# A change to a kernel

A Trainium2 kernel in Tile. Each change is traced through the code before it is run; then its result is given, and at the end why.

## The inputs

From the reference program:

~~~python
D_MODEL = 1024
BATCH = 1
SEQ = 256
DEPTH = 2
GRID_W = 64
CTX_LEN = 256
EPS = 1e-6
HA = 4
DKA = 128
DVA = 128
CONV_K = 3
CHUNK_A = 64
HB = 4
DKB = 64
DVB = 128
GATE_RANK = 16
GATE_NORM = 16.0
CHUNK_B = 16
HC = 4
DKC = 64
DVC = 128
Q_BLOCK = 128
ROPE_THETA = 10000.0
D_FF = 2816
N_EXPERTS = 8
TOP_K = 2
N_DENSE = (DEPTH + 1) // 2
N_MOE = DEPTH // 2
CONV_CH = 2 * HA * DKA + HA * DVA
IN_SIZES = (HA * DKA, HA * DKA, HA * DVA, HA * DVA, 2 * HA, 2 * HA,
            HB * DKB, HB * DKB, HB * DVB, HB * DVB, 2 * GATE_RANK,
            2 * HC * DKC, 2 * HC * DKC, HC * DVC,
            3 * D_MODEL)
IN_COLS = sum(IN_SIZES)
kernel_name = 'hybrid_deltanet_gla_diffattn_moe_dit'
_drawn_inputs = setup_inputs
def setup_inputs(seed: int = 0) -> dict:
    key = jax.random.key(seed)
    ks = iter(jax.random.split(key, 40))
    f32 = jnp.float32
    def nrm(shape, scale):
        return jax.random.normal(next(ks), shape, f32) * scale
    def gain(shape):
        return 1.0 + nrm(shape, 0.02)
    dt = jnp.exp(jax.random.uniform(next(ks), (DEPTH, 2, HA), f32, math.log(1e-3), math.log(1e-1)))
    return {
        'x': nrm((BATCH, SEQ, D_MODEL), 1.0),
        'c': nrm((BATCH, D_MODEL), 1.0),
        'ctx': nrm((BATCH, CTX_LEN, D_MODEL), 1.0),
        'c_ctx': nrm((D_MODEL,), 1.0),
        'w_mod': nrm((DEPTH, D_MODEL, 6 * D_MODEL), 0.5 * D_MODEL ** -0.5),
        'b_mod': nrm((DEPTH, 6 * D_MODEL), 0.01),
        'norm1_g': gain((DEPTH, D_MODEL)),
        'norm2_g': gain((DEPTH, D_MODEL)),
        'w_in': nrm((DEPTH, D_MODEL, IN_COLS), D_MODEL ** -0.5),
        'conv_a': nrm((DEPTH, CONV_K, CONV_CH), CONV_K ** -0.5),
        'a_log': jnp.log(jax.random.uniform(next(ks), (DEPTH, 2, HA), f32, 1.0, 16.0)),
        'dt_bias': dt + jnp.log(-jnp.expm1(-dt)),
        'gn_a': gain((DEPTH, DVA)),
        'w_gate2': nrm((DEPTH, 2, GATE_RANK, HB * DKB), GATE_RANK ** -0.5),
        'b_gate': nrm((DEPTH, 2, HB * DKB), 0.1),
        'gn_b': gain((DEPTH, DVB)),
        'lam_c': nrm((DEPTH, 4, DKC), 0.1),
        'gn_c': gain((DEPTH, DVC)),
        'w_o_a': nrm((DEPTH, HA * DVA, D_MODEL), (HA * DVA) ** -0.5),
        'w_o_b': nrm((DEPTH, HB * DVB, D_MODEL), (HB * DVB) ** -0.5),
        'w_o_c': nrm((DEPTH, HC * DVC, D_MODEL), (HC * DVC) ** -0.5),
        'w_out': nrm((DEPTH, D_MODEL, D_MODEL), D_MODEL ** -0.5),
        'ffn_w1': nrm((N_DENSE, D_MODEL, D_FF), D_MODEL ** -0.5),
        'ffn_w3': nrm((N_DENSE, D_MODEL, D_FF), D_MODEL ** -0.5),
        'ffn_w2': nrm((N_DENSE, D_FF, D_MODEL), D_FF ** -0.5),
        'router_w': nrm((N_MOE, D_MODEL, N_EXPERTS), D_MODEL ** -0.5),
        'moe_w1': nrm((N_MOE, N_EXPERTS, D_MODEL, D_FF), D_MODEL ** -0.5),
        'moe_w3': nrm((N_MOE, N_EXPERTS, D_MODEL, D_FF), D_MODEL ** -0.5),
        'moe_w2': nrm((N_MOE, N_EXPERTS, D_FF, D_MODEL), D_FF ** -0.5),
        'final_g': gain((D_MODEL,)),
    }
def setup_inputs(seed=0):
    import zlib
    import numpy as np
    out = dict(_drawn_inputs(seed))
    spreads = {}
    factors = {'norm1_g': 4.164,
     'norm2_g': 8.078,
     'gn_a': 6.517,
     'b_gate': 3.369,
     'gn_b': 5.965,
     'gn_c': 47.56,
     'final_g': 8.472}
    for name, (base, spread) in spreads.items():
        noise = np.random.default_rng([zlib.crc32(name.encode()), seed]).standard_normal(out[name].shape)
        drawn = base * np.exp(spread * noise) if base else spread * noise
        out[name] = __import__('jax').numpy.asarray(drawn.astype(out[name].dtype))
    for name, factor in factors.items():
        out[name] = (out[name] * factor).astype(out[name].dtype)
    return out
~~~

## The kernel

This version passes the check below. Parts that the changes do not touch are left out, as marked.

~~~python
import math
from contextlib import ExitStack
import numpy as np
import concourse.bass as bass
import concourse.tile as tile
from concourse import mybir
F32 = mybir.dt.float32
F32R = mybir.dt.float32r
U8 = mybir.dt.uint8
I32 = mybir.dt.int32
AF = mybir.ActivationFunctionType
OP = mybir.AluOpType
AX = mybir.AxisListType
DM = 1024
NT = 512
EPS = 1e-6
LEVELS = (64, 32, 16, 8, 4, 2, 1)
N_CH, N_SM, N_SD = 14, 8, 4
MOE_RAW = (1, 0, 0, 1, 0, 0)
MOE_PART = (1, 1, 1, 0)
def _fm(a, k):
    return a.reshape(k, 128, a.shape[-1]).transpose(1, 0, 2)
def _rows(v):
    return np.broadcast_to(v.reshape(1, -1), (128, v.size))
PAR = {}
def _par_cols():
    o = 0
    sizes = [("cc", 16), ("fin", 8), ("rout", 64)]
    for l in range(2):
        sizes += [(f"bmod{l}", 48), (f"n1{l}", 8), (f"n2{l}", 8), (f"conv{l}", 36), (f"gna{l}", 1),
                  (f"gnb{l}", 1), (f"gnc{l}", 1), (f"alog{l}", 8), (f"dtb{l}", 8), (f"lam{l}", 4)]
    for n, s in sizes:
        PAR[n] = (o, o + s)
        o += s
    return o
PAR_W = _par_cols()
CST = {}
for _i, (_n, _s) in enumerate([("ident", 128), ("tri0", 128), ("tri1", 128), ("neg0", 128),
                               ("neg1", 128), ("perm", 128), ("iota", 128), ("cos", 256), ("sin", 256), ("e8", 8)]):
    _o = max([v[1] for v in CST.values()], default=0)
    CST[_n] = (_o, _o + _s)
CST_W = max(v[1] for v in CST.values())
def _constants():
    t = np.arange(128)[:, None]
    x = np.arange(128)[None, :]
    c = np.zeros((128, CST_W), np.float32)
    def put(n, v):
        a, b = CST[n]
        c[:v.shape[0], a:b] = v
# ... lines 50 to 84 left out
    w[1] = w[0][:, ::-1, ::-1]
    wl = w.transpose(2, 0, 1, 3).reshape(128, 2, 1152)
    dm = (np.arange(128) % 32 >= 16)
    mk = np.zeros((128, 2 * 7 * 64 + 4), np.float32)
    mk[:, :896] = m.transpose(2, 0, 1, 3).reshape(128, 896)
    mk[:, 896] = dm
    return c, np.ascontiguousarray(wl), mk
UNITS = ([(0, i) for i in range(2)] + [(512, i) for i in range(2)] + [(1024, i) for i in range(2)]
         + [(1536, i) for i in range(2)] + [(2064, 0), (2320, 0)] + [(3088, 0), (3088, 1)]
         + [(3632, 0), (3632, 1), (4144, 0), (4144, 1)] + [(2576, 0), (2576, 1)] + [(4656, 0), (4656, 1)]
         + [(5168 + 1024 * j, n) for n in range(4) for j in range(3)])
U_QA, U_KA, U_VA, U_ZA, U_QB, U_KB, U_RB, U_QC, U_KC, U_VB, U_VC, U_G = 0, 2, 4, 6, 8, 9, 10, 12, 14, 16, 18, 20
def _pack(i):
# ... lines 98 to 102 left out
    def put(n, v):
        p, q = PAR[n]
        par[:, p:q] = v.reshape(128, q - p)
# ... lines 106 to 120 left out
    a["bg"] = np.stack([_rows(i["b_gate"][l]) for l in range(2)])
    a["cst"], a["wl"], a["mk"] = _constants()
    w2 = np.zeros((32, 2, 2, 256), f)
    for l in range(2):
        for d in range(2):
            w2[d * 16:(d + 1) * 16, l, d] = i["w_gate2"][l, d]
    a["w2g"] = w2.reshape(32, 1024)
    a["wmod"] = np.ascontiguousarray(i["w_mod"].reshape(2, 8, 128, 24, 256).transpose(0, 3, 2, 1, 4)).reshape(2, 24, 128, 2048)
    win = np.empty((2, 32, 128, 8, 256), f)
# ... lines 130 to 156 left out
class Prog:
    def __init__(self, tc, I, out, es, dbg=None, stop=None):
        self.tc, self.nc, self.I, self.out, self.dbg, self.stop = tc, tc.nc, I, out, dbg, stop
        self.cp = es.enter_context(tc.tile_pool(name="cst", bufs=1))
        self.st = es.enter_context(tc.tile_pool(name="stream", bufs=1))
        self.wk = es.enter_context(tc.tile_pool(name="work", bufs=1))
        self.pp = es.enter_context(tc.tile_pool(name="psum", bufs=1, space=bass.MemoryType.PSUM))
    def ch(self, shape, name, dt=F32):
        return self.wk.tile([128] + shape, dt, name=name, tag="c", bufs=N_CH)
    def sm(self, shape, name, dt=F32):
        return self.wk.tile([128] + shape, dt, name=name, tag="s", bufs=N_SM)
    def sd(self, shape, name, dt=F32):
        return self.wk.tile([128] + shape, dt, name=name, tag="d", bufs=N_SD)
    def ti(self, shape, name, dt=F32):
        return self.wk.tile([128] + shape, dt, name=name, tag="t", bufs=9)
    def pm(self, shape=(512,), name="pm"):
        return self.pp.tile([128] + list(shape), F32, name=name, tag="mm", bufs=3)
    def pq(self, shape=(512,), name="pq"):
        return self.pp.tile([128] + list(shape), F32, name=name, tag="q", bufs=5)
    def con(self, shape, name, dt=F32):
        return self.cp.tile(shape, dt, name=name, bufs=1)
    def dump(self, name, ap):
        if self.dbg is not None and name in self.dbg:
            self.nc.sync.dma_start(self.dbg[name], ap)
    def load(self, src, shape, tag="raw"):
        n = shape[0]
        if tag == "raw":
            r = self.st.tile([128] + shape, F32, name="raw", tag="raw", bufs=2)
        else:
            r = self.ch(shape, "rawc")
        self.nc.sync.dma_start(r, src.rearrange("p (a b) -> p a b", a=n))
        return r
    def part(self, v):
        nc = self.nc
        h = self.st.tile(list(v.shape), F32R, name="whi", tag="hi", bufs=3)
        l = self.st.tile(list(v.shape), F32R, name="wlo", tag="lo", bufs=3)
        nc.scalar.copy(h, v)
        nc.vector.tensor_sub(l, v, h.bitcast(F32))
        return h, l
    def split(self, hi, lo, src, n_src=None):
        self.nc.scalar.copy(hi, src)
        self.nc.vector.tensor_sub(lo, src, hi.bitcast(F32))
    def mm3(self, p, wh, wl, ah, al, first, last):
        mm = self.nc.tensor.matmul
        mm(p, wh, ah, start=first, stop=False)
        mm(p, wh, al, start=False, stop=False)
        mm(p, wl, ah, start=False, stop=last)
    def setup(self):
        nc, I = self.nc, self.I
        par = self.con([128, PAR_W], "par")
        nc.sync.dma_start(par[:, :PAR["bmod1"][0]], I["par"][:, :PAR["bmod1"][0]])
        self.P = lambda n: par[:, PAR[n][0]:PAR[n][1]]
        cst = self.con([128, CST_W], "cstt")
        nc.sync.dma_start(cst, I["cst"])
        self.C = lambda n: cst[:, CST[n][0]:CST[n][1]]
        self.par = par
        ones = self.con([128, 128], "ones")
        nc.vector.memset(ones, 1.0)
        self.ones = ones
        cb = self.con([128, 4], "cb")
        for k, v in enumerate((EPS, math.log(128 ** -0.5), 1.0, 0.0)):
            nc.vector.memset(cb[:, k:k + 1], v)
        self.eps, self.lnq, self.one, self.zero = (cb[:, k:k + 1] for k in range(4))
        cs = self.con([128, 8, 2], "cs")
        nc.scalar.activation(cs, self.P("cc").rearrange("p (k c) -> p k c", c=2), AF.Silu)
        self.cs = cs
        self.exp_tables()
        self.mod = [self.con([128, 48, 2], f"mod{l}") for l in range(2)]
        self.A = {}
    def setup2(self):
        nc, I = self.nc, self.I
        nc.sync.dma_start(self.par[:, PAR["bmod1"][0]:], I["par"][:, PAR["bmod1"][0]:])
        mk = self.con([128, 900], "mk", U8)
        r = self.st.tile([128, 900], F32, name="raw", tag="raw", bufs=2)
        nc.sync.dma_start(r, I["mk"])
        nc.vector.tensor_copy(mk, r)
        self.mask = mk[:, :896].rearrange("p (d l i) -> p d l i", d=2, l=7)
        self.dmask = mk[:, 896:897]
        wl = self.con([128, 2, 1152], "wlr", F32R)
        for d in range(2):
            r = self.st.tile([128, 1152], F32, name="raw", tag="raw", bufs=2)
            nc.sync.dma_start(r, I["wl"][:, d])
            nc.scalar.copy(wl[:, d], r)
        self.wl = wl
        w2 = self.con([32, 1024], "w2t")
        nc.sync.dma_start(w2, I["w2g"])
        self.w2 = w2
        self.nlam = []
        for l in range(2):
            lam = self.P(f"lam{l}").rearrange("p (a b) -> p a b", a=2)
            t = self.ti([2], "lamt")
            nc.vector.tensor_mul(t, lam[:, :, 0], lam[:, :, 1])
            q = self.pq((2,))
            nc.tensor.matmul(q, self.ones, t, start=True, stop=True)
            s = self.ti([2], "lams")
            nc.scalar.activation(s, q, AF.Exp)
            nl = self.con([128, 1], f"nlam{l}")
            li = 0.8 - 0.6 * math.exp(-0.3 * l)
            nc.vector.tensor_sub(nl, s[:, 1:2], s[:, 0:1])
            nc.vector.tensor_scalar(nl, nl, -li, None, op0=OP.add)
            self.nlam.append(nl)
            g = self.con([128, 1], f"gnc{l}")
            nc.vector.tensor_scalar(g, self.P(f"gnc{l}"), 1.0 - li, None, op0=OP.mult)
            self.A["gnc", l] = g
    def mod_unit(self, l, u):
        nc = self.nc
        w = self.load(self.I["wmod"][l, u], [8, 256])
        p = self.pm()
        for k in range(8):
            nc.tensor.matmul(p[:2, :256], self.cs[:, k], w[:, k], start=k == 0, stop=k == 7)
        r = self.wk.tile([128, 256], F32, name="modr", tag="mr", bufs=2)
        nc.scalar.copy(r[:2], p[:2, :256])
        q = self.pm()
        for a in range(2):
            nc.tensor.transpose(q[:, 2 * a:2 * a + 2], r[:2, a * 128:(a + 1) * 128], self.C("ident")[:2, :2])
        b = self.P(f"bmod{l}")[:, 2 * u:2 * u + 2]
        nc.vector.tensor_add(self.mod[l][:, 2 * u:2 * u + 2, :], q[:, :4].rearrange("p (a b) -> p a b", a=2),
                             b[:, :, None].to_broadcast([128, 2, 2]))
    def mod_a(self, l, i):
        nc = self.nc
        a = self.con([128, 8, 2], f"A{l}{i}")
        s = (1 if i == 1 else 4) * 8
        nc.vector.scalar_tensor_tensor(a, self.mod[l][:, s:s + 8], 1.0,
                                       self.P(f"n{i}{l}")[:, :, None].to_broadcast([128, 8, 2]),
                                       op0=OP.add, op1=OP.mult)
        self.A[l, i] = a
    def exp_tables(self):
        self.tc.keep_in_program_order(self.nc.scalar.preload_act_table_set("natural_log_exp_and_others"))
    def sigmoid(self, dst, x):
        nc = self.nc
        nc.scalar.activation(dst, x, AF.Exp, scale=-1.0)
        nc.scalar.activation(dst, dst, AF.Ln, bias=self.one)
        nc.scalar.activation(dst, dst, AF.Exp, scale=-1.0)
    def rstd(self, ps, n, scale, bias=None):
        nc = self.nc
        t = self.sd([512], "rs")
        nc.scalar.activation(t[:, :n], ps, AF.Ln, bias=self.eps, scale=scale)
        nc.scalar.activation(t[:, :n], t[:, :n], AF.Exp, bias=self.zero if bias is None else bias, scale=-0.5)
        return t
    def norm_stats(self, x):
        nc = self.nc
        p = self.pq()
        for k in range(0, 8, 2):
            sq = self.sd([2, 256], "sq")
            nc.scalar.activation(sq, x[:, k:k + 2], AF.Square)
            for a in range(2):
                nc.tensor.matmul(p[:, :256], self.ones, sq[:, a], start=k + a == 0, stop=k + a == 7)
        return self.rstd(p[:, :256], 256, 1.0 / DM)
    def norm_mod(self, l, i, x, c0):
        nc = self.nc
        A = self.A[l, i]
        s = 0 if i == 1 else 24
        B = self.mod[l][:, s:s + 8]
        n = 512 - c0
        per = 2048 // n
        HH, HL = [], []
        for H, nm in ((HH, "hh"), (HL, "hl")):
            for j in range(8 // per):
                t = self.ch([per, n], nm, F32R)
                H += [t[:, k] for k in range(per)]
        for (a, b, m) in ((0, 256, 1), (256, 512, 0)):
# ... lines 318 to 331 left out
    def proj(self, l, u, H, c0=0, c1=512):
        hh, hl = H
        w = self.load(self.I["win"][l, u], [8, 256])
        for c in range(2):
            wh, wl = self.part(w[:, :, c * 128:(c + 1) * 128])
            p = self.pm()
            for k in range(8):
                self.mm3(p[:, :c1 - c0], wh[:, k], wl[:, k], hh[k][:, c0:c1], hl[k][:, c0:c1], k == 0, k == 7)
            yield p[:, :c1 - c0]
    def proj_tok(self, l, u, H, dst):
        nc = self.nc
        hh, hl = H
        for c in range(2):
            w = self.load(self.I["win"][l, u + c], [8, 256])
            ws = [self.part(w[:, 4 * j:4 * j + 4]) for j in range(2)]
            for t in range(4):
                p = self.pm()
                s = slice(t * 128, (t + 1) * 128)
                for k in range(8):
                    wh, wl = ws[k // 4]
                    self.mm3(p[:, :256], hh[k][:, s], hl[k][:, s], wh[:, k % 4], wl[:, k % 4], k == 0, k == 7)
                nc.scalar.copy(dst[:, t, c * 256:(c + 1) * 256], p[:, :256])
    def a_proj(self, l, H):
        nc = self.nc
        conv = self.P(f"conv{l}").rearrange("p (c k) -> p c k", k=3)
        T = {}
        for n, u0, c0 in (("k", U_KA, 0), ("v", U_VA, 0), ("q", U_QA, 256 * l)):
            nt = 512 - c0
            T[n] = self.ch([4, nt], n + "T")
            ct = {"q": 0, "k": 4, "v": 8}[n]
            for u in range(2):
                for c, p in enumerate(self.proj(l, u0 + u, H, c0)):
# ... lines 364 to 376 left out
                    if n != "v":
                        sq = self.sd([512], "sq")
                        nc.scalar.activation(sq[:, :nt], d, AF.Square)
                        ps = self.pq()
                        nc.tensor.matmul(ps[:, :nt], self.ones, sq[:, :nt], start=True, stop=True)
                        rs = self.rstd(ps[:, :nt], nt, 1.0, self.lnq if n == "q" else None)
                        nc.vector.tensor_mul(d, d, rs[:, :nt])
        self.T = T
    def small_proj(self, l, H):
        nc = self.nc
        hh, hl = H
        wh, wl = self.part(self.load(self.I["wsm"][l], [8, 48]))
        p = self.pm()
        for k in range(8):
            self.mm3(p[:48], wh[:, k], wl[:, k], hh[k], hl[k], k == 0, k == 7)
        smt = self.con([48, 512], "smt")
        nc.scalar.copy(smt, p[:48])
        self.glr = smt
        q = self.pq((4, 48))
        for t in range(4):
            nc.tensor.transpose(q[:, t], smt[:, t * 128:(t + 1) * 128], self.C("ident")[:48, :48])
        X = self.sm([4, 16], "X")
        nc.vector.tensor_scalar(X[:, :, 0:8], q[:, :, 32:40], -1.0, None, op0=OP.mult)
# ... lines 400 to 411 left out
        D = {n: self.con([128, 2, 4, 4], n) for n in ("beta", "gc", "negc", "bk", "egl")}
# ... lines 413 to 426 left out
    def a_rows(self, d, tt):
        R = self.pq((4, 128), "R")
        for h in range(4):
            self.nc.tensor.transpose(R[:, h], self.D["gc"][:, d, tt, h:h + 1].to_broadcast([128, 128]),
                                     self.C("ident"))
        return R
    def a_prep(self, l):
# ... lines 434 to 442 left out
        for tt in range(4):
# ... lines 444 to 448 left out
        for tt in range(4):
# ... lines 450 to 456 left out
            G = self.pq((4, 128), "G")
            for h in range(4):
                nc.tensor.matmul(G[:, h], T["k"][:, h, cs], T["k"][:, h, cs], start=True, stop=True)
            if out:
                QK = self.pq((4, 128), "QK")
                for h in range(4):
                    nc.tensor.matmul(QK[:, h], T["k"][:, h, cs], T["q"][:, h, qs], start=True, stop=True)
            for d in range(2):
                R = self.a_rows(d, tt)
                E = self.sm([4, 128], "E")
# ... lines 467 to 476 left out
    def a_inv(self, s):
        nc = self.nc
        U = s["U"]
# ... lines 480 to 515 left out
        Q = W1.rearrange("p a i j -> p (a i j)").rearrange("p (d m j) -> p d m j", d=2, m=16)
# ... lines 517 to 526 left out
        for size in (32, 64):
            nm = 512 // size
            for m0 in range(0, 16, nm):
                for d in range(2):
# ... lines 531 to 534 left out
                    V = self.sm([nm, size], "V")
                    rng = []
                    for pr in range(64 // size):
                        r0 = pr * 2 * size
                        lo, hi = slice(r0, r0 + size), slice(r0 + size, r0 + 2 * size)
                        J, K = (lo, hi) if d == 0 else (hi, lo)
# ... lines 541 to 545 left out
                    for J, K, qj in rng:
                        for n, m in enumerate(ms):
                            mm(x[J, n], V[K, n], U[d][K, m, K], start=True, stop=True)
                        nc.vector.tensor_scalar(U[d][J, mv, K], x[J], -1.0, None, op0=OP.mult)
                    if size == 32:
                        J, K, qj = rng[d]
                        y = self.pq((nm, size), "y")
                        for n, m in enumerate(ms):
                            mm(y[K, n], U[d][K, m, K], V[K, n], start=True, stop=True)
                        nc.scalar.activation(Q[K, d, mv, qj], y[K], AF.Copy, scale=-1.0)
    def a_scan(self, l, s):
        nc, D, T = self.nc, self.D, self.T
        t0 = 2 * l
        oT = self.ch([4, 512 - 256 * l], "oTa")
        mm = nc.tensor.matmul
        bc = lambda n, d, tt: D[n][:, d, tt][:, :, None].to_broadcast([128, 4, 128])
        S = [None, None]
        wT = {}
        order = [[0, 1, 2, 3], [1, 0, 3, 2]]
        def wt(i, d):
            tt = order[d][i]
            X = self.sm([4, 128], "Xs")
            nc.vector.tensor_mul(X, s["U"][d][:, 4 * tt:4 * tt + 4], bc("negc", d, tt))
            p = self.pq((4, 128), "w")
            for h in range(4):
                mm(p[:, h], s["k"][:, tt, h], X[:, h], start=True, stop=True)
            wT[d] = self.sm([4, 128], "wT")
            nc.scalar.copy(wT[d], p)
        for i in range(4):
            for d in range(2):
# ... lines 576 to 580 left out
                V = self.pq((4, 128), "V")
# ... lines 582 to 591 left out
                if out:
                    vn = self.sm([4, 128], "vn")
                    nc.vector.tensor_mul(vn, V, bc("beta", d, tt))
                    if i:
                        R = self.a_rows(d, tt)
# ... lines 597 to 604 left out
                    if i % 2 == 0:
                        nc.scalar.copy(oT[:, :, qs], o)
                    else:
                        nc.vector.tensor_add(oT[:, :, qs], oT[:, :, qs], o)
                if i < 3:
                    Sn = self.sm([4, 128], "S")
                    if not i:
                        nc.scalar.copy(Sn, sp)
                    else:
                        for h in range(4):
# ... lines 615 to 618 left out
    def head_out(self, l, oT, gn, H, u, name):
# ... lines 620 to 622 left out
        if l == 0:
            yh = self.ch([4, 512], "yh", F32R)
            yl = self.ch([4, 512], "yl", F32R)
        else:
            y = self.ch([2, 4, 256], "yhl", F32R)
            yh, yl = y[:, 0], y[:, 1]
        for h in range(4):
            o = oT[:, h]
            if u is not None and h % 2 == 0:
                pz = self.proj(l, u + h // 2, H, c0)
            sq = self.sd([512], "sq")
            nc.scalar.activation(sq[:, :n], o, AF.Square)
            ps = self.pm()
            nc.tensor.matmul(ps[:, :n], self.ones, sq[:, :n], start=True, stop=True)
            if u is None:
                rs = self.rstd(ps[:, :n], n, 1.0 / 128)
                nc.vector.scalar_tensor_tensor(o, o, gn, rs[:, :n], op0=OP.mult, op1=OP.mult)
            else:
                pv = next(pz)
                z = self.sd([512], "z")
                nc.scalar.activation(z[:, :n], pv, AF.Exp, scale=-1.0)
                nc.vector.scalar_tensor_tensor(o, o, gn, pv, op0=OP.mult, op1=OP.mult)
# ... lines 645 to 648 left out
                nc.vector.tensor_mul(o, o, z[:, :n])
            self.split(yh[:, h], yl[:, h], o)
        if self.dbg is not None and f"{name}{l}" in self.dbg:
            nc.sync.dma_start(self.dbg[f"{name}{l}"][:, :, c0:512], oT)
        return yh, yl
    def delta(self, l, H):
        self.small_proj(l, H)
        self.a_proj(l, H)
        s = self.a_prep(l)
        self.a_inv(s)
        return self.a_scan(l, s)
    def gla_proj(self, l, H):
        nc = self.nc
        q0 = 256 * l
        qk = self.ch([2, 2, 512], "qkB")
        for n, u, c0, sc in ((0, U_QB, q0, 0.125), (1, U_KB, 0, 1.0)):
            for c, p in enumerate(self.proj(l, u, H, c0)):
                nc.scalar.activation(qk[:, n, c, c0:512], p, AF.Copy, scale=sc)
        vB = self.ch([4, 512], "vB")
        self.proj_tok(l, U_VB, H, vB)
        return qk, vB
    def gla(self, l, H, qkv):
        nc = self.nc
        mm = nc.tensor.matmul
        qk, vB = qkv
        oT = self.ch([4, 512 - 256 * l], "oTb")
        S = [None, None]
        G = {}
        bg = self.con([128, 512], "bg")
        nc.sync.dma_start(bg, self.I["bg"][l])
        def logdecay(tt):
            p = self.pq()
            nc.tensor.matmul(p, self.glr[0:32, tt * 128:(tt + 1) * 128], self.w2[:, l * 512:(l + 1) * 512],
                             start=True, stop=True)
            x = self.sm([512], "gx")
            nc.vector.tensor_add(x, p, bg)
            e = self.sm([512], "ge")
            nc.scalar.activation(e, x, AF.Abs)
            nc.scalar.activation(e, e, AF.Exp, scale=-1.0)
            nc.scalar.activation(e, e, AF.Ln, bias=self.one)
            nc.vector.scalar_tensor_tensor(x, x, 0.0, e, op0=OP.min, op1=OP.subtract)
            self.split(gg[:, tt % 2, 0], gg[:, tt % 2, 1], x)
            G[tt] = gg[:, tt % 2]
        for g in range(2):
            out = l == 0 or g == 1
            gg = self.ch([2, 2, 512], "gg", F32R)
            logdecay(2 * g)
            logdecay(2 * g + 1)
            for i in range(2):
                first = g == 0 and i == 0
                last = g == 1 and i == 1
                for d in range(2):
                    t = i if d == 0 else 1 - i
                    tt = 2 * g + t
                    cs = slice(tt * 128, (tt + 1) * 128)
                    Sn = None if last else self.sm([2, 128], "Sb")
                    q = [qk[:, 0, hp, cs] for hp in range(2)]
                    k = [qk[:, 1, hp, cs] for hp in range(2)]
                    rows = [slice(0, 64), slice(64, 128)]
                    egl = [None, None]
                    kq = self.sm([4, 128], "kq")
                    kt, qe = [kq[:, 0], kq[:, 1]], [kq[:, 2], kq[:, 3]]
                    if out:
                        AT = self.sm([2, 2, 128], "ATb")
                        AT = [AT[:, 0], AT[:, 1]]
# ... lines 714 to 723 left out
                    for j, (c0, c1) in enumerate(((0, 3), (3, 6), (6, 9)) if out else ((0, 2),)):
                        FK, FQ = [None, None], [None, None]
                        for hp in range(2):
                            gs = slice(d * 256 + hp * 128, d * 256 + (hp + 1) * 128)
                            f = self.pq((3, 128), "F")
                            w = self.wl[:, d, c0 * 128:c1 * 128]
                            fv = f[:, :c1 - c0]
                            mm(fv, G[tt][:, 0, gs], w, start=True, stop=False)
                            mm(fv, G[tt][:, 1, gs], w, start=False, stop=True)
                            F = self.sm([3, 128], "Fe")
                            nc.scalar.activation(F[:, :c1 - c0], fv, AF.Exp, scale=1.0 / 16)
                            if j == 0:
                                if not last:
                                    kg = self.sm([128], "kg")
                                    nc.vector.tensor_mul(kg, k[hp], F[:, 1])
                                    tp = self.pq((128,), "tp")
                                    nc.tensor.transpose(tp, kg, self.C("ident"))
                                    nc.scalar.copy(kt[hp], tp)
                                    egl[hp] = self.ti([1], "eglb")
                                    nc.gpsimd.tensor_copy(egl[hp], F[:, 0, 127:128] if d == 0 else F[:, 0, 0:1])
# ... lines 744 to 766 left out
                    if out:
                        for a, r in enumerate(rows):
# ... lines 769 to 775 left out
                            if i == 0:
                                nc.scalar.copy(ov, o)
                            else:
                                nc.vector.tensor_add(ov, ov, o)
                    if not last:
                        sp = self.pq((2, 128), "sp")
                        for hp in range(2):
# ... lines 783 to 785 left out
                            if first:
                                nc.scalar.copy(Sn[:, hp], sp[:, hp])
                            else:
                                nc.vector.scalar_tensor_tensor(Sn[:, hp], S[d][:, hp], egl[hp], sp[:, hp],
# ... lines 790 to 792 left out
    def diff_proj(self, l, H):
        nc = self.nc
        q0 = 256 * l
        mm = nc.tensor.matmul
        T = []
        for n, u0, c0, sc in (("q", U_QC, q0, 0.125), ("k", U_KC, 0, 1.0)):
            t = self.ch([4, 512 - c0], n + "C")
            T.append(t)
            for u in range(2):
                for c, p in enumerate(self.proj(l, u0 + u, H, c0)):
                    h = 2 * u + c
                    if c0 == 0:
                        nc.scalar.activation(t[:, h, 0:256], p[:, 0:256], AF.Copy, scale=sc)
                    raw = self.sd([256], "ra")
                    nc.scalar.activation(raw, p[:, 256 - c0:512 - c0], AF.Copy, scale=sc)
                    pp = self.pm()
                    mm(pp[:, :256], self.C("perm"), raw, start=True, stop=True)
                    r2 = self.sd([256], "rb")
                    nc.vector.tensor_mul(r2, pp[:, :256], self.C("sin"))
                    nc.vector.tensor_mul(raw, raw, self.C("cos"))
# ... lines 813 to 817 left out
    def diff(self, l, H, qkv):
# ... lines 819 to 822 left out
        for qt in range(2 * l, 4):
# ... lines 824 to 826 left out
            for h in range(4):
# ... lines 828 to 845 left out
                PT = self.sm([4, 128], "PT")
# ... lines 847 to 851 left out
    def residual(self, x, k, p, c0, gate):
        nc = self.nc
        for a, b, m in ((0, 256, 1), (256, 512, 0)):
            if a < c0:
                continue
            xv = x[a // 256][:, k]
            nc.vector.scalar_tensor_tensor(xv, p[:, a - c0:b - c0], gate[:, k, m:m + 1], xv, op0=OP.mult, op1=OP.add)
# ... lines 859 to 862 left out
        yh, yl = y
# ... lines 864 to 881 left out
    def wide(self, l, name, dt=F32):
        n = 512 - 256 * l
        per = 2048 // n
        ts = [self.ch([per, n], name, dt) for _ in range(8 // per)]
        return [ts[k // per][:, k % per] for k in range(8)]
    def mix_out(self, l, m, x):
# ... lines 888 to 892 left out
        for pr in range(4):
            w = self.load(self.I["wout"][l, pr], [8, 256])
            for c in range(2):
                wh, wl = self.part(w[:, :, c * 128:(c + 1) * 128])
                p = self.pm()
                for k in range(8):
                    self.mm3(p[:, :n], wh[:, k], wl[:, k], mh[k], ml[k], k == 0, k == 7)
                self.residual(x, 2 * pr + c, p[:, :n], c0, self.mod[l][:, 16:24])
    def ffn(self, x, H):
        nc = self.nc
        hh, hl = H
        for half in range(2):
            mh = [self.ch([4, 512], "fh", F32R) for _ in range(3)]
            ml = [self.ch([4, 512], "fl", F32R) for _ in range(3)]
            for u in range(11):
                w = self.load(self.I["f13"][half * 11 + u], [8, 256])
                ps = []
                for c in range(2):
                    wh, wl = self.part(w[:, :, c * 128:(c + 1) * 128])
                    p = self.pm()
                    for k in range(8):
                        self.mm3(p, wh[:, k], wl[:, k], hh[k], hl[k], k == 0, k == 7)
                    ps.append(p)
                s = self.sm([512], "si")
# ... lines 917 to 919 left out
            for n in range(8):
# ... lines 921 to 923 left out
                for k in range(11):
                    wh, wl = ws[k // 6]
                    self.mm3(p, wh[:, k % 6], wl[:, k % 6], mh[k // 4][:, k % 4], ml[k // 4][:, k % 4], k == 0, k == 10)
                self.residual(x, n, p, 0, self.mod[0][:, 40:48])
    def route(self, H):
        nc = self.nc
        hh, hl = H
        mm = nc.tensor.matmul
        rt = self.sm([2, 8, 8], "rt", F32R)
        self.split(rt[:, 0], rt[:, 1], self.P("rout").rearrange("p (k e) -> p k e", e=8))
# ... lines 934 to 938 left out
        lt = self.sm([256], "lt")
        nc.scalar.copy(lt[:8], p[:8, :256])
        q = self.pq((2, 8))
        for t in range(2):
            nc.tensor.transpose(q[:, t], lt[:8, t * 128:(t + 1) * 128], self.C("ident")[:8, :8])
        R = {n: self.con([128, 2, 8], n) for n in ("lg", "oh1", "oh2", "sel", "gate", "pos")}
        lg = R["lg"]
# ... lines 946 to 949 left out
        e8 = self.C("e8")[:, None].to_broadcast([128, 2, 8])
        for j, oh in enumerate((R["oh1"], R["oh2"])):
            m = mx[:, j]
            nc.vector.tensor_reduce(m, lg, axis=AX.X, op=OP.max)
            nc.vector.tensor_tensor(oh, lg, b8(m), op=OP.is_equal)
            nc.vector.tensor_mul(oh, oh, e8)
            mi = self.ti([2], "mi")
            nc.vector.tensor_reduce(mi, oh, axis=AX.X, op=OP.max)
            nc.vector.tensor_tensor(oh, oh, b8(mi), op=OP.is_equal)
            if j == 0:
                nc.vector.scalar_tensor_tensor(lg, oh, -3.0e38, lg, op0=OP.mult, op1=OP.add)
        w = self.ti([3, 2], "w")
        nc.vector.tensor_sub(w[:, 0], mx[:, 1], mx[:, 0])
# ... lines 963 to 977 left out
        nc.vector.tensor_sub(R["pos"], q[:, 0:2], sel)
        R["most"] = self.con([128, 1], "most")
        nc.vector.tensor_reduce(R["most"], q[:, 2], axis=AX.X, op=OP.max)
        self.R = R
        ht = []
        for n, h in enumerate((hh, hl)):
            t_ = self.ch([2, 1024], "ht", F32R)
            for t in range(2):
                for j in range(2):
                    p = self.pq((4, 128))
                    for k in range(4):
                        nc.tensor.transpose(p[:, k], h[4 * j + k][:, t * 128:(t + 1) * 128].bitcast(F32),
                                            self.C("ident"))
                    nc.scalar.copy(t_[:, t, j * 512:(j + 1) * 512], p.rearrange("p a b -> p (a b)"))
            ht.append(t_)
        self.ht = ht
    def raw_tag(self):
        self.n_raw = (self.n_raw + 1) % len(MOE_RAW)
        return "raw" if MOE_RAW[self.n_raw] else "c"
    def part_moe(self, v):
        self.n_part = (self.n_part + 1) % len(MOE_PART)
        if MOE_PART[self.n_part]:
            return self.part(v)
        nc = self.nc
        t = self.ch([2] + list(v.shape[1:]), "wp", F32R)
        h, l = t[:, 0], t[:, 1]
        nc.scalar.copy(h, v)
        nc.vector.tensor_sub(l, v, h.bitcast(F32))
        return h, l
    def experts(self, base, x):
        nc, R = self.nc, self.R
        mm = nc.tensor.matmul
        pos = R["pos"]
        if base:
            pos = self.ti([2, 8], "pos2")
            nc.vector.tensor_scalar(pos, R["pos"], -float(base), None, op0=OP.add)
        def gather(e):
            oh = self.sm([2, 2, 128], "oh", F32R)
            for t in range(2):
                for a in range(2):
                    nc.vector.tensor_scalar(oh[:, t, a], self.C("iota"), pos[:, t, e + a:e + a + 1],
                                            R["sel"][:, t, e + a:e + a + 1], op0=OP.is_equal, op1=OP.mult)
            ohT = self.sm([2, 256], "ohT", F32R)
            p = self.pm((2, 256))
            for a in range(2):
                for t in range(2):
                    nc.tensor.transpose(p[:, a, t * 128:(t + 1) * 128], oh[:, t, a].bitcast(F32), self.C("ident"))
            nc.scalar.copy(ohT, p)
            q = self.pm((2,))
            for a in range(2):
                for t in range(2):
                    mm(q[:, a:a + 1], oh[:, t, a].bitcast(F32), R["gate"][:, t, e + a:e + a + 1],
                       start=t == 0, stop=t == 1)
            gs = self.ti([2], "gs")
            nc.vector.tensor_copy(gs, q)
            hg = [self.ch([8, 256], "hg", F32R) for n in range(2)]
            G[e // 2] = hg, ohT, gs
            for k in range(0, 8, 2):
                for n in range(2):
                    p = self.pm((2, 256))
                    for a in range(2):
                        f = (k + a) * 128
                        for t in range(2):
                            mm(p[:, a], self.ht[n][:, t, f:f + 128], oh[:, t].rearrange("p a b -> p (a b)"),
                               start=t == 0, stop=t == 1)
                    nc.scalar.copy(hg[n][:, k:k + 2], p)
                yield
        def up(e, fb):
            hg = G[e // 2][0]
            es = slice((e % 2) * 128, (e % 2 + 1) * 128)
            p = self.pm()
            for j in range(2):
                w = self.load(self.I["m13"][e, fb, j], [4, 512], self.raw_tag())
                for k in range(4):
                    if k % 2 == 0:
                        wh, wl = self.part_moe(w[:, k:k + 2])
                    kk = 4 * j + k
                    self.mm3(p, hg[0][:, kk, es], hg[1][:, kk, es], wh[:, k % 2], wl[:, k % 2], kk == 0, kk == 7)
            s = self.sm([256], "ms")
            nc.scalar.activation(s, p[:, :256], AF.Silu)
            nc.vector.tensor_mul(s, s, p[:, 256:])
            return s
        def down(e, fb, s):
            if fb == 0:
                Y[e] = [self.pq((512,), "y") for _ in range(2)]
            tp = self.pq((2, 128), "tp")
            for a in range(2):
                nc.tensor.transpose(tp[:, a], s[:, a * 128:(a + 1) * 128], self.C("ident"))
            m = self.sm([2, 2, 128], "mt", F32R)
            nc.scalar.copy(m[:, 0], tp)
            nc.vector.tensor_sub(m[:, 1], tp, m[:, 0].bitcast(F32))
            w = self.load(self.I["m2"][e, fb], [2, 1024], self.raw_tag())
            for a in range(2):
                wh, wl = self.part_moe(w[:, a])
                for b in range(2):
                    bs = slice(b * 512, (b + 1) * 512)
                    self.mm3(Y[e][b], m[:, 0, a], m[:, 1, a], wh[:, bs], wl[:, bs],
                             fb == 0 and a == 0, fb == 10 and a == 1)
        def back(e):
            ohT, gs = G[e // 2][1:]
            for b in range(2):
                f = self.sm([512], "yf")
                nc.vector.tensor_scalar(f, Y[e][b], gs[:, e % 2:e % 2 + 1], None, op0=OP.mult)
                yh, yl = self.sm([512], "yh", F32R), self.sm([512], "yl", F32R)
                self.split(yh, yl, f)
                for c in range(2):
                    p = self.pm((2, 256))
                    for a in range(2):
                        fs = slice((2 * c + a) * 128, (2 * c + a + 1) * 128)
                        mm(p[:, a], yh[:, fs], ohT[:, e % 2], start=True, stop=False)
                        mm(p[:, a], yl[:, fs], ohT[:, e % 2], start=False, stop=True)
                    for a in range(2):
                        k = 4 * b + 2 * c + a
                        nc.vector.scalar_tensor_tensor(x[:, k], p[:, a], self.mod[1][:, 40 + k, 0:1], x[:, k],
                                                       op0=OP.mult, op1=OP.add)
        G, Y = {}, {}
        for _ in gather(0):
            pass
        prev, nxt = None, None
        for e in range(8):
            for fb in range(11):
                s = up(e, fb)
                if prev:
                    down(*prev)
                prev = (e, fb, s)
                if fb == 2 and e:
                    back(e - 1)
                if fb == 4 and e % 2 and e < 7:
                    nxt = gather(e + 1)
                if nxt:
                    next(nxt, None)
            if e == 6 and not base:
                R["cnt"] = self.con([128, 1], "cnt", I32)
                self.tc.keep_in_program_order(nc.vector.tensor_copy(R["cnt"], R["most"]))
        down(*prev)
        back(7)
    def moe(self, x, H):
        nc, tc = self.nc, self.tc
        self.route(H)
        self.n_raw = self.n_part = 0
        self.experts(0, x)
        with tc.If(nc.values_load(self.R["cnt"][0:1, 0:1], min_val=0, max_val=256) > 128):
            self.experts(128, x)
    def load_x(self):
        x = [self.ch([8, 256], f"x{j}") for j in range(2)]
        for j in range(2):
            self.nc.sync.dma_start(x[j], self.I["x"][j])
        return x
    def run(self):
# ... lines 1127 to 1133 left out
        for l in range(2):
            H = self.norm_mod(l, 1, x, 0)
# ... lines 1136 to 1169 left out
            if l == 0:
                H = self.norm_mod(l, 2, x, 0)
# ... lines 1172 to 1177 left out
            else:
                H = self.norm_mod(l, 2, x, 256)
                self.moe(x[1], H)
        else:
            self.exp_tables()
            rs = self.norm_stats(x[1])
            o = self.ch([8, 256], "o")
            for k in range(8):
                nc.vector.scalar_tensor_tensor(o[:, k], x[1][:, k], self.P("fin")[:, k:k + 1],
                                               rs[:, :256], op0=OP.mult, op1=OP.mult)
            nc.sync.dma_start(self.out, o)
def program(tc, I, out, dbg=None, stop=None):
    with ExitStack() as es:
        Prog(tc, I, out, es, dbg, stop).run()
def kernel(**inputs):
    import concourse.bacc as _bacc
# ... lines 1194 to 1197 left out
    for name, a in packed.items():
        a = np.ascontiguousarray(a)
        arrays[f"in_{name}_dram"] = a
        args[name] = nc.dram_tensor(f"in_{name}_dram", a.shape, mybir.dt.from_np(a.dtype), kind="ExternalInput").ap()
    out = nc.dram_tensor("out_0_dram", (128, 8, 256), F32, kind="ExternalOutput").ap()
    with tile.TileContext(nc) as tc:
        program(tc, args, out)
    r = _run(nc, [arrays], core_ids=[0])
# ... lines 1206 to 1208 left out
~~~

## The check

Each version is built for the chip and then run in the instruction-level simulator with its race detector on. The run must end, and the outputs must be finite and agree with the reference within bounds. A version can fail by a data race, a semaphore race, a deadlock, NaN or inf, wrong values, a read of memory that it has not written, or a refusal by the build. The simulator fills memory that was never written with NaN and refuses most reads of bytes that still belong to an earlier tile. Tile gives a tile its slot at its first write; tiles of one tag take their slots in the order in which the code first writes them, while other ready work may be reordered; a deadlock over slots is found when the kernel is built.

## Change 1, to the kernel above

~~~diff
--- before.py
+++ after.py
@@ -15,7 +15,7 @@
 NT = 512
 EPS = 1e-6
 LEVELS = (64, 32, 16, 8, 4, 2, 1)
-N_CH, N_SM, N_SD = 14, 8, 4
+N_CH, N_SM, N_SD = 14, 8, 6
 MOE_RAW = (1, 0, 0, 1, 0, 0)
 MOE_PART = (1, 1, 1, 0)
 def _fm(a, k):
@@ -238,9 +238,6 @@
             nc.sync.dma_start(r, I["wl"][:, d])
             nc.scalar.copy(wl[:, d], r)
         self.wl = wl
-        w2 = self.con([32, 1024], "w2t")
-        nc.sync.dma_start(w2, I["w2g"])
-        self.w2 = w2
         self.nlam = []
         for l in range(2):
             lam = self.P(f"lam{l}").rearrange("p (a b) -> p a b", a=2)
@@ -264,7 +261,7 @@
         p = self.pm()
         for k in range(8):
             nc.tensor.matmul(p[:2, :256], self.cs[:, k], w[:, k], start=k == 0, stop=k == 7)
-        r = self.wk.tile([128, 256], F32, name="modr", tag="mr", bufs=2)
+        r = self.sd([256], "modr")
         nc.scalar.copy(r[:2], p[:2, :256])
         q = self.pm()
         for a in range(2):
@@ -676,9 +673,11 @@
         G = {}
         bg = self.con([128, 512], "bg")
         nc.sync.dma_start(bg, self.I["bg"][l])
+        w2 = self.con([32, 512], "w2t")
+        nc.sync.dma_start(w2, self.I["w2g"][:, l * 512:(l + 1) * 512])
         def logdecay(tt):
             p = self.pq()
-            nc.tensor.matmul(p, self.glr[0:32, tt * 128:(tt + 1) * 128], self.w2[:, l * 512:(l + 1) * 512],
+            nc.tensor.matmul(p, self.glr[0:32, tt * 128:(tt + 1) * 128], w2,
                              start=True, stop=True)
             x = self.sm([512], "gx")
             nc.vector.tensor_add(x, p, bg)
@@ -1011,13 +1010,16 @@
         if base:
             pos = self.ti([2, 8], "pos2")
             nc.vector.tensor_scalar(pos, R["pos"], -float(base), None, op0=OP.add)
+        big = [self.ch([8, 256], "hg", F32R) for _ in range(2)]
+        HG = [[[t[:, k:k + 2] for k in range(0, 8, 2)] for t in big],
+              [[self.sm([2, 256], "hg", F32R) for _ in range(4)] for _ in range(2)]]
         def gather(e):
-            oh = self.sm([2, 2, 128], "oh", F32R)
+            oh = self.sd([2, 2, 128], "oh", F32R)
             for t in range(2):
                 for a in range(2):
                     nc.vector.tensor_scalar(oh[:, t, a], self.C("iota"), pos[:, t, e + a:e + a + 1],
                                             R["sel"][:, t, e + a:e + a + 1], op0=OP.is_equal, op1=OP.mult)
-            ohT = self.sm([2, 256], "ohT", F32R)
+            ohT = self.sd([2, 256], "ohT", F32R)
             p = self.pm((2, 256))
             for a in range(2):
                 for t in range(2):
@@ -1030,7 +1032,7 @@
                        start=t == 0, stop=t == 1)
             gs = self.ti([2], "gs")
             nc.vector.tensor_copy(gs, q)
-            hg = [self.ch([8, 256], "hg", F32R) for n in range(2)]
+            hg = HG[e // 2 % 2]
             G[e // 2] = hg, ohT, gs
             for k in range(0, 8, 2):
                 for n in range(2):
@@ -1040,7 +1042,7 @@
                         for t in range(2):
                             mm(p[:, a], self.ht[n][:, t, f:f + 128], oh[:, t].rearrange("p a b -> p (a b)"),
                                start=t == 0, stop=t == 1)
-                    nc.scalar.copy(hg[n][:, k:k + 2], p)
+                    nc.scalar.copy(hg[n][k // 2], p)
                 yield
         def up(e, fb):
             hg = G[e // 2][0]
@@ -1052,8 +1054,8 @@
                     if k % 2 == 0:
                         wh, wl = self.part_moe(w[:, k:k + 2])
                     kk = 4 * j + k
-                    self.mm3(p, hg[0][:, kk, es], hg[1][:, kk, es], wh[:, k % 2], wl[:, k % 2], kk == 0, kk == 7)
-            s = self.sm([256], "ms")
+                    self.mm3(p, hg[0][kk // 2][:, kk % 2, es], hg[1][kk // 2][:, kk % 2, es], wh[:, k % 2], wl[:, k % 2], kk == 0, kk == 7)
+            s = self.sd([256], "ms")
             nc.scalar.activation(s, p[:, :256], AF.Silu)
             nc.vector.tensor_mul(s, s, p[:, 256:])
             return s
@@ -1063,7 +1065,7 @@
             tp = self.pq((2, 128), "tp")
             for a in range(2):
                 nc.tensor.transpose(tp[:, a], s[:, a * 128:(a + 1) * 128], self.C("ident"))
-            m = self.sm([2, 2, 128], "mt", F32R)
+            m = self.sd([2, 2, 128], "mt", F32R)
             nc.scalar.copy(m[:, 0], tp)
             nc.vector.tensor_sub(m[:, 1], tp, m[:, 0].bitcast(F32))
             w = self.load(self.I["m2"][e, fb], [2, 1024], self.raw_tag())
@@ -1076,9 +1078,9 @@
         def back(e):
             ohT, gs = G[e // 2][1:]
             for b in range(2):
-                f = self.sm([512], "yf")
+                f = self.sd([512], "yf")
                 nc.vector.tensor_scalar(f, Y[e][b], gs[:, e % 2:e % 2 + 1], None, op0=OP.mult)
-                yh, yl = self.sm([512], "yh", F32R), self.sm([512], "yl", F32R)
+                yh, yl = self.sd([512], "yh", F32R), self.sd([512], "yl", F32R)
                 self.split(yh, yl, f)
                 for c in range(2):
                     p = self.pm((2, 256))
~~~

### Trace

1. The hunks in order.
 - `N_SD` goes from 4 to 6: two more slots for tag "d".
 - `setup2` loses `w2t` [32,1024], its DMA and `self.w2`.
 - `mod_unit`: `modr` moves from tag "mr" (2 slots) to "d".
 - `gla`: a `w2t` [32,512] is loaded per layer, and `logdecay` reads it as `w2`.
 - `experts`: `big` (two "c" tiles) and eight [2,256] "s" tiles form `HG`.
 - `gather`: `oh` and `ohT` move to "d"; `hg` becomes `HG[e // 2 % 2]`; the copy targets `hg[n][k // 2]`.
 - `up`: new indexing, and `ms` moves to "d".
 - `down`: `mt` moves to "d".
 - `back`: `yf`, `yh`, `yl` move to "d".

2. Space. A "d" slot is 2048 bytes per partition, set by `sq` at [2,256] fp32. Two more slots add 4096. Tag "mr" held 2 x 1024 = 2048, now gone. `w2t` shrinks from 4096 to 2048. The net is 4096 - 2048 - 2048 = 0. The other moved tiles are no larger: `oh` and `mt` are 2x2x128x4 = 2048, `ohT` is 2x256x4 = 2048, `yf` is 2048 and `ms` is 1024. An "s" slot already held 2048-byte tiles such as `E` [4,128], so the new `hg` tiles do not widen it. The total equals that of the passing version.

3. The gate weights. Does `w2` hold the right columns? `_pack` fills `w2[..., l, d]` in a (32,2,2,256) array and reshapes it to (32,1024), so layer l occupies columns 512l to 512l+511. The DMA takes exactly `l * 512:(l + 1) * 512`, the slice the old matmul used. The operand is [32,512] at partition 0, matching `self.glr[0:32, ...]`. The output is 512 fp32, one bank. The DMA precedes every `logdecay` call, and Tile makes the matmul wait for it.
 In layer 1 the name "w2t" is requested again with one buffer. The layer 0 tile is last read by its `logdecay(3)` matmul, which needs nothing from layer 1, so the second DMA can proceed. A use of `self.w2` or a rebinding of `w2` inside the omitted lines of `gla` or `run` cannot be checked here; every printed use is converted.

4. `modr`. `nc.scalar.copy(r[:2], p[:2, :256])` writes two partitions, and both transposes read `r[:2]` only, so no unwritten byte is read. Its life ends with those transposes. `q` comes from tag "mm", and no later "d" tile is needed to finish. The callers lie in omitted lines of `run`; the tile is dead when `mod_unit` returns, and it needs one slot out of six where other code had four.

5. `HG` indexing. For k=0,2,4,6, `k // 2` is 0..3. `big` entries are `t[:, 0:2]` to `t[:, 6:8]`, shape [128,2,256], the same as `p`. In `up`, kk=0 reads entry 0 row 0, kk=5 reads entry 2 row 1, and kk=7 reads entry 3 row 1. The old address `hg[:, kk]` was the same data. `es` still cuts 128 of 256 columns. The F32R dtype is kept for both sets and the writer is still the ScalarE copy.

6. Is an `HG` set overwritten while still needed? Pair 0 (e=0,1) uses set 0. gather(2) starts at e=1, fb=4 and writes set 1, which is idle. gather(4) starts at e=3, fb=4 and writes set 0, last read by up(1,10). gather(6) at e=5 writes set 1, last read by up(3,10). All earlier readers precede the writes in code, and Tile tracks the write-after-read on the same tile. `back` takes only `ohT, gs` from `G`, so it never touches an overwritten `hg`.

7. Tag "s". The eight small `hg` tiles take all 8 slots from gather(2) until up(7,10). Does anything else in `experts` ask for "s" meanwhile? `oh`, `ohT`, `ms`, `mt`, `yf`, `yh` and `yl` now all use `sd`, and no `self.sm` call remains there besides `HG`. `route` stores its lasting results in `con` tiles and the `ht` tiles of tag "c", and `back(7)` uses "d". The second call, inside `tc.If`, asks for eight new ones after the first call's readers are done. Creation order differs from first-write order (k outside, n inside), but slots are given at first write.

8. Tag "d", the tight count, by code order.
 - e=1, fb=4: after `down`, ohT0 and one `ms` live; `oh` and `ohT1` make 4.
 - e=1, fb=5: `up` adds a second `ms` (5), and `down` adds `mt` (6). The old `ms` and `mt` then end. The same holds at fb=6 and 7.
 - fb=8: `oh` had its last matmul at fb=7, so the peak is 5.
 - e=2, fb=2: `back(1)` runs after `down`. ohT0, ohT1, the current `ms`, `yf`, `yh` and `yl` make 6.
 - b=1: the second `yf` takes the slot of the first, dead after `split`. The second `yh` and `yl` wait for the b=0 matmuls, already issued, which need only "mm" slots freed by the vector adds.
 - e=7, fb=2: `back(6)` has one `ohT`, the current `ms` and three, which make 5; the final `back(7)`: one `ohT` plus three; both below 6.
 The peak is exactly six, never seven.

9. Could reordering turn six of six into a cycle? A later `ms` cannot take a slot before an earlier `yl`, because first writes within a tag keep code order. `up(2,3)` may hold one "mm" bank while its `ms` waits, but every "mm" tile of `back(1)` comes before it in that tag. The oldest unfinished work can thus always finish.

10. Tag "c". Formerly two pairs of `hg` could be live at the overlap (4 slots); now `big` takes 2 there. Demand from `load` and `part_moe` is unchanged, so pressure falls.

11. Engines and PSUM. No instruction changes engine, and `start`/`stop` flags and PSUM tags are untouched. ScalarE and VectorE may read PSUM and write SBUF, as the Trainium skill's PSUM page states; GpSimd gets no new operand.

12. Weighing. No fault was found. The riskiest new access is the trio `yf`, `yh`, `yl` with both `ohT` tiles and one `ms` alive. `N_SD = 6` and the placement of `back` after `down`, where `mt` is dead, close it. The forecast is a pass, the residue being the omitted callers.

Verdict before the run: it passes the check (chance of passing: 88 in 100).

### Result

The version passed the check.

## Why change 1 passed

A near version deadlocked:

~~~text
DeadlockException: Deadlock detected!
Tile yl_16860 (needed by I-16862, InstTensorTensor from kernel.py::198) is waiting for a slot of tag 'd' of pool 'work' (bufs=4); all of that tag's slots are held by ohT_14847, ohT_16123, yf_16857, yh_16859.
Tile whi_16952 (needed by I-16954, InstTensorCopy from kernel.py::193) is waiting for a slot of tag 'hi' of pool 'stream' (bufs=3); all of that tag's slots are held by whi_16900, whi_16910, whi_16931.
Tile raw_17122 (needed by I-17123, InstDMACopy from kernel.py::187) is waiting for a slot of tag 'raw' (without tag= or offset=, a tile's tag is its name) of pool 'stream' (bufs=2); all of that tag's slots are held by raw_16973, raw_17047.
[cut]
~~~

From that version to this one:

~~~diff
--- before.py
+++ after.py
@@ -16,5 +16,5 @@
 EPS = 1e-6
 LEVELS = (64, 32, 16, 8, 4, 2, 1)
-N_CH, N_SM, N_SD = 14, 8, 4
+N_CH, N_SM, N_SD = 14, 8, 6
 MOE_RAW = (1, 0, 0, 1, 0, 0)
 MOE_PART = (1, 1, 1, 0)
@@ -239,7 +239,4 @@
             nc.scalar.copy(wl[:, d], r)
         self.wl = wl
-        w2 = self.con([32, 1024], "w2t")
-        nc.sync.dma_start(w2, I["w2g"])
-        self.w2 = w2
         self.nlam = []
         for l in range(2):
@@ -265,5 +262,5 @@
         for k in range(8):
             nc.tensor.matmul(p[:2, :256], self.cs[:, k], w[:, k], start=k == 0, stop=k == 7)
-        r = self.wk.tile([128, 256], F32, name="modr", tag="mr", bufs=2)
+        r = self.sd([256], "modr")
         nc.scalar.copy(r[:2], p[:2, :256])
         q = self.pm()
@@ -677,7 +674,9 @@
         bg = self.con([128, 512], "bg")
         nc.sync.dma_start(bg, self.I["bg"][l])
+        w2 = self.con([32, 512], "w2t")
+        nc.sync.dma_start(w2, self.I["w2g"][:, l * 512:(l + 1) * 512])
         def logdecay(tt):
             p = self.pq()
-            nc.tensor.matmul(p, self.glr[0:32, tt * 128:(tt + 1) * 128], self.w2[:, l * 512:(l + 1) * 512],
+            nc.tensor.matmul(p, self.glr[0:32, tt * 128:(tt + 1) * 128], w2,
                              start=True, stop=True)
             x = self.sm([512], "gx")
~~~

The tightest place is `back`, called in `experts` at `fb == 2`. For e=2 the `ohT` of pair 0 is still needed by `back(1)`, and `gather(2)` has already written the `ohT` of pair 1. `self.split(yh, yl, f)` then needs `yf`, `yh` and `yl` together, because `tensor_sub(lo, src, hi.bitcast(F32))` reads `src` and `hi` while it writes `lo`. That is five "d" tiles, or six while the current `ms` waits for the transposes of `down`. `N_SD = 6` in `N_CH, N_SM, N_SD = 14, 8, 6` covers this.

The near version had 4. Its message names exactly this set: `yl_16860` waits for tag 'd', and all slots are held by `ohT_14847`, `ohT_16123`, `yf_16857` and `yh_16859`. No holder can leave first: `yf` and `yh` wait for the subtraction that writes `yl`, and both `ohT` tiles have later readers. No `ms` is among the holders; its transposes likely ran ahead of `back`. The waits on 'hi' and 'raw' are likely consequences.

The deciding rule, that a tile waits until a slot of its tag is free, comes from the message. The need for five comes from the code. Whether five slots would do is not run.

On a chip. No chip run of this version is shown, and a pass in the simulator leaves that open.

The trace in hindsight. Step 8 decided it: it found `back(1)` at e=2, fb=2 with both `ohT` tiles, `ms`, `yf`, `yh` and `yl`, six against six slots. The near message confirms five of those names.

Step 8 is false in smaller counts. "`down` adds `mt` (6)" should be 5: the old `ms` is last read by the transposes into `tp`, before `mt` is first written. For the same reason "fb=8 ... the peak is 5" should be 4: two `ohT`, the new `ms`, and the old `ms` or `mt`. The maximum of six at `back` stands.

The pass settles the doubts of steps 3 and 4 about omitted lines of `gla` and `run`. Step 2's net of zero bytes recounts correctly.

To carry over. When temporaries are moved to another pool tag, count that tag's tiles live together at the point where long-lived ones from two loop stages overlap, here two `ohT` plus `yf`, `yh`, `yl` and possibly `ms`, and compare the count with the slots.
